# A change to a kernel

A Trainium2 kernel in Tile. Each change is traced through the code before it is run; then its result is given, and at the end why.

## The reference

~~~python
import numpy as np
def setup_inputs():
    batch, n_heads, seq, head_dim = 8, 12, 1024, 64
    return {
        "attn_weights": np.random.randn(batch, n_heads, seq, seq).astype(np.float32),
        "v": np.random.randn(batch, n_heads, seq, head_dim).astype(np.float32),
    }
def reference(attn_weights: np.ndarray, v: np.ndarray) -> np.ndarray:
    return np.einsum('bhqs,bhsd->bhqd', attn_weights, v).astype(np.float32)
import numpy as _np_drawn
_drawn = setup_inputs
def setup_inputs():
    _np_drawn.random.seed(5946337)
    return _drawn()
~~~

## The kernel

This version passes the check below.

~~~python
from contextlib import ExitStack
import concourse.bass as bass
import concourse.tile as tile
from concourse import bass_utils, mybir
from concourse.bass import ds, ts
from concourse._compat import with_exitstack
@with_exitstack
def kernel_body(
    ctx: ExitStack,
    tc: tile.TileContext,
    attn_weights: bass.AP,
    v: bass.AP,
    out: bass.AP,
):
    nc = tc.nc
    fp32 = mybir.dt.float32
    bf16 = mybir.dt.bfloat16
    PE = mybir.EngineType.PE
    B, H, Q, S = attn_weights.shape
    D = v.shape[-1]
    NH = B * H
    P = 128
    VH = 4
    VP = P // VH
    G = Q // VP // 2
    GH = G // 2
    HP = P // 2
    KW = S // (2 * P)
    SB = S // P
    VB = S // VP // SB
    NV = NH // VH
    NU = 2 * NV
    LOOPED = NV - 1
    HELD = 4
    HELD_FROM = LOOPED - HELD
    BY_SYNC = HELD_FROM + 2
    NO = HELD + 2
    pieces_of = {
        NU - 2: [(0, GH), (GH, GH)],
        NU - 1: [(0, 4), (4, 4), (8, 4), (12, 4)],
    }
    attn_q = attn_weights.rearrange("b (hq four) (p r) s -> (b hq) (four p) (r s)", four=VH, p=VP)
    attn_p = attn_weights.rearrange("b (hp two) (p g) s -> (b hp) (two p) (g s)", two=2, p=HP)
    out_q = out.rearrange("b (hq four) (p r) d -> (b hq) (four p) (r d)", four=VH, p=VP)
    out_p = out.rearrange("b (hp two) (p g) d -> (b hp) (two p) g d", two=2, p=HP)
    v_g = v.rearrange("b (hq four) (p r) d -> (b hq) (four p) (r d)", four=VH, p=VP)
    def on_dve(g):
        return g % 8 in (0, 2, 4, 5, 7)
    def count_of(g):
        return sum(on_dve(x) == on_dve(g) for x in range(g + 1))
    PER_DVE = sum(on_dve(g) for g in range(G))
    PER_ACT = G - PER_DVE
    with tc.tile_critical(no_gpsimd_drain=True):
        sem = tc.alloc_semaphore
        sb = lambda name, shape, dt: nc.alloc_sbuf_tensor(name, shape, dt).ap()
        ident = sb("ident", [P, P], fp32)
        spread = sb("spread", [P, VB, P], bf16)
        abf = [sb(f"abf{i}", [P, G, S], bf16) for i in range(2)]
        at = sb("at", [P, G, KW, P, 2], bf16)
        v32 = sb("v32", [P, VB, SB * D], fp32)
        vr = sb("vr", [P, VB, SB * D], bf16)
        vbf = sb("vbf", [P, SB, VH, D], bf16)
        ot = sb("ot", [P, GH, P], fp32)
        osb = [sb(f"osb{i}", [P, 2 * G, D], fp32) for i in range(NO)]
        osb_last = [sb(f"osb_last{i}", [P, G, D], fp32) for i in range(2)]
        bank = [nc.alloc_psum_tensor(f"bank{i}", [P, 512], fp32).ap() for i in range(8)]
        pt = [b.rearrange("p (k j) -> p k j", k=KW) for b in bank[:4]]
        po = bank[4:6]
        px = bank[6:8]
        s_abf = [sem(f"s_abf{i}") for i in range(2)]
        s_piece = {
            (n, k): (s_abf[n % 2], 16 * (n // 2 + 1)) if k == 0 else (sem(f"s_piece{n}_{k}"), 16)
            for n in pieces_of
            for k in range(len(pieces_of[n]))
        }
        s_v0, s_v = sem("s_v0"), sem("s_v")
        s_osb = [sem(f"s_osb{i}") for i in range(NO)]
        s_end = sem("s_end")
        s_t = {True: sem("s_t_dve"), False: sem("s_t_act")}
        s_sp = [sem("s_sp_dve"), sem("s_sp_act")]
        s_m = [sem("s_m_dve"), sem("s_m_act")]
        s_back = sem("s_back")
        s_cp = [sem(f"s_cp{g}") for g in range(G - 4)]
        s_last = [sem("s_last_dve"), sem("s_last_act")]
        s_ot = [sem(f"s_ot{h}") for h in range(2)]
        s_vbf = [sem(f"s_vbf{h}") for h in range(2)]
        s_out, s_fin = sem("s_out"), [sem("s_fin0"), sem("s_fin1")]
        s_memset, s_const, s_vr = sem("s_memset"), sem("s_const"), sem("s_vr")
        pe = nc.tensor
        def transpose_g(a, g, n):
            if g >= 4:
                pe.wait_ge(s_cp[g - 4], n)
            words = a[:, g].bitcast(fp32).rearrange("p (c k) -> p k c", k=KW)
            for k in range(KW):
                last = pe.matmul(
                    out=pt[g % 4][:, k],
                    lhsT=words[:, k],
                    rhs=ident,
                    is_transpose=True,
                    start=(k == 0),
                    stop=(k == KW - 1),
                )
            last.then_inc(s_t[on_dve(g)])
        def spread_v(heads, banks):
            for h, ps in zip(heads, banks):
                rows = ds(h * VP, VP)
                for b in range(VB):
                    last = pe.matmul(
                        out=ps,
                        lhsT=spread[rows, b],
                        rhs=vr[rows, b],
                        start=(b == 0),
                        stop=(b == VB - 1),
                    )
                last.then_inc(s_sp[h % 2])
        def transpose_back():
            for k in range(2):
                for j in range(4):
                    last = pe.matmul(
                        out=px[k][:, ds(j * P, P)],
                        lhsT=ot[:, 4 * k + j],
                        rhs=ident,
                        is_transpose=True,
                        start=(j == 0),
                        stop=(j == 3),
                    )
                last.then_inc(s_back)
        def multiply(outs, h, half, np_, col):
            n = 0
            for kw in range(KW):
                for par in range(2):
                    last = pe.matmul(
                        out=outs,
                        lhsT=vbf[:, 2 * kw + par, h],
                        rhs=at[:, ds(half * GH, GH), kw, ds(col * np_, np_), par],
                        start=(n == 0),
                        stop=(n == SB - 1),
                    )
                    n += 1
            return last
        def wait_both(s, n):
            for x in s:
                pe.wait_ge(x, n)
        def pe_unit(i, n, loaded, it):
            pe.wait_ge(*loaded)
            for g in range(G):
                transpose_g(abf[i], g, n)
            wait_both(s_ot, n)
            if i == 0:
                pe.wait_ge(s_vr, it)
                spread_v(range(VH), po + px)
                wait_both(s_vbf, it * 2)
            transpose_back()
            wait_both(s_last, n)
            for hp in range(2):
                for h in range(2):
                    for half in range(2):
                        outs = po[hp][ds(half * D, D), ds(h * GH * VP, GH * VP)]
                        last = multiply(outs, 2 * hp + h, half, VP, 2 * hp + h)
                last.then_inc(s_m[hp])
        def pair_half(t, half):
            for h in range(2):
                last = multiply(po[h][ds(half * D, D)], 2 * t + h, half, HP, h)
                if half == 1:
                    last.then_inc(s_m[h])
        pe.wait_ge(s_const, 1 + VH)
        with nc.Fori(1, LOOPED + 1, 1, engines=(PE,)) as it:
            loaded = pe.snap(it * 16)
            second = pe.snap(it * 2)
            first = pe.snap(second - 1)
            pe_unit(0, first, (s_abf[0], loaded), it)
            pe_unit(1, second, (s_abf[1], loaded), it)
        for t in range(2):
            n = NU - 2 + t
            starts = {g0: k for k, (g0, gn) in enumerate(pieces_of[n])}
            for g in range(G):
                if g in starts:
                    pe.wait_ge(*s_piece[n, starts[g]])
                if t == 1 and g == 12:
                    wait_both(s_vbf, n + 1)
                    pair_half(t, 0)
                transpose_g(abf[t], g, n + 1)
                if g == (G - 1 if t == 0 else 3):
                    wait_both(s_ot, n + 1)
                    if t == 0:
                        pe.wait_ge(s_vr, NV)
                    spread_v((2 * t, 2 * t + 1), po)
                    transpose_back()
            if t == 0:
                wait_both(s_vbf, n + 1)
            wait_both(s_last, n + 1)
            for half in range(t, 2):
                pair_half(t, half)
        wait_both(s_ot, NU + 1)
        transpose_back()
        def engine(dve):
            eng = nc.vector if dve else nc.scalar
            copy = nc.vector.tensor_copy if dve else nc.scalar.copy
            per = PER_DVE if dve else PER_ACT
            e = 0 if dve else 1
            spreads = 0
            def spread_copy(h, ps):
                nonlocal spreads
                spreads += 1
                eng.wait_ge(s_sp[e], spreads)
                copy(
                    out=vbf[:, :, h], in_=ps.rearrange("p (k d) -> p k d", k=SB)
                ).then_inc(s_vbf[e])
            def back_copy(n, k):
                if n < NU - 2:
                    if n % 2 == 0 and k == 0 and n // 2 >= NO:
                        eng.wait_ge(s_osb[n // 2 % NO], 16 * (n // 2 // NO))
                    rows = osb[n // 2 % NO][:, ds(n % 2 * G, G)]
                else:
                    rows = osb_last[n % 2]
                halves = rows.rearrange("p (half j) d -> p half j d", half=2)
                eng.wait_ge(s_back, 2 * (n + 1) + k + 1)
                return copy(
                    out=halves[:, :, ds(4 * k, 4)].rearrange("p half j d -> p j half d"),
                    in_=px[k].rearrange("p (j half d) -> p j half d", half=2, d=D),
                )
            def middle(n):
                if n < NU - 2:
                    if n % 2 == 0:
                        spread_copy(e, po[e])
                        spread_copy(2 + e, px[e])
                else:
                    spread_copy(2 * (n % 2) + e, po[e])
                if not dve and n > 0:
                    back_copy(n - 1, 0)
                    back_copy(n - 1, 1).then_inc(s_out)
            for n in range(NU):
                for g in range(G):
                    if on_dve(g) == dve:
                        eng.wait_ge(s_t[dve], n * per + count_of(g))
                        ins = copy(
                            out=at[:, g].rearrange("c k j two -> c (k j two)"),
                            in_=bank[g % 4].bitcast(bf16),
                        )
                        if g < G - 4:
                            ins.then_inc(s_cp[g])
                        elif g == (G - 1 if dve else G - 2):
                            ins.then_inc(s_last[e])
                    if g == 3 and n == NU - 1:
                        middle(n)
                if n < NU - 1:
                    middle(n)
                eng.wait_ge(s_m[e], n + 1)
                if n < NU - 2:
                    o = ot.rearrange("c j (h p) -> c h j p", h=VH)[:, ds(2 * e, 2)]
                    x = po[e].rearrange("c (h j p) -> c h j p", h=2, j=GH)
                else:
                    o = ot.rearrange("c j (h p) -> c h j p", h=2)[:, e]
                    x = po[e].rearrange("c (j p) -> c j p", j=GH)
                copy(out=o, in_=x).then_inc(s_ot[e])
            back_copy(NU - 1, 1 - e).then_inc(s_fin[1 - e])
        nc.vector.memset(ident, 0.0).then_inc(s_memset)
        nc.vector.memset(spread, 0.0).then_inc(s_memset)
        for h in range(2):
            nc.vector.memset(ot[:, :, ds(h * HP, HP)], 0.0).then_inc(s_ot[h])
        nc.vector.wait_ge(s_v0, 16)
        nc.vector.tensor_copy(out=vr, in_=v32).then_inc(s_vr)
        engine(True)
        engine(False)
        pool = nc.gpsimd
        def load_attn(n):
            for k, (g0, gn) in enumerate(pieces_of.get(n, [(0, G)])):
                if n < NU - 2:
                    in_ = attn_q[n // 2][:, ds(n % 2 * G * S, G * S)]
                else:
                    in_ = attn_p[n][:, ds(g0 * S, gn * S)]
                pool.dma_start(
                    out=abf[n % 2][:, ds(g0, gn)].rearrange("p g s -> p (g s)"), in_=in_
                ).then_inc(s_abf[n % 2] if k == 0 else s_piece[n, k][0], 16)
        def load_v(iv):
            pool.dma_start(
                out=vr.rearrange("p b x -> p (b x)"), in_=v_g[iv]
            ).then_inc(s_v, 16)
        def store(q, by_sync=False):
            eng = nc.sync if by_sync else pool
            eng.wait_ge(s_out, 2 * q + 2)
            eng.dma_start(
                out=out_q[q],
                in_=osb[q % NO].rearrange("p r d -> p (r d)"),
                **({} if by_sync else {"single_packet": True}),
            ).then_inc(s_end if by_sync else s_osb[q % NO], 16)
        load_attn(0)
        load_attn(1)
        pool.wait_ge(s_memset, 2)
        pool.affine_select(
            out=ident,
            in_=ident,
            compare_op=mybir.AluOpType.not_equal,
            fill=1.0,
            base=0,
            pattern=[[-1, P]],
            channel_multiplier=1,
        ).then_inc(s_const)
        for h in range(VH):
            pool.wait_ge(s_const, h + 1)
            pool.affine_select(
                out=spread[ds(h * VP, VP)],
                in_=spread[ds(h * VP, VP)],
                compare_op=mybir.AluOpType.not_equal,
                fill=1.0,
                base=0,
                pattern=[[1, VB], [-1, P]],
                channel_multiplier=VB,
            ).then_inc(s_const)
        for n in range(NU - 2):
            pool.wait_ge(s_t[True], (n + 1) * PER_DVE)
            load_attn(n + 2)
            if n % 2 == 0:
                q = n // 2
                for s in s_sp:
                    pool.wait_ge(s, 2 * q + 2)
                load_v(q + 1)
                if 0 < q <= HELD_FROM:
                    store(q - 1)
        for q in range(HELD_FROM, BY_SYNC):
            store(q)
        pool.drain()
        nc.sync.dma_start(out=v32.rearrange("p b x -> p (b x)"), in_=v_g[0]).then_inc(s_v0, 16)
        for iv in range(1, NV):
            nc.sync.wait_ge(s_v, 16 * iv)
            nc.sync.sem_inc(s_vr)
        nc.sync.wait_ge(*s_piece[NU - 1, len(pieces_of[NU - 1]) - 1])
        for q in range(BY_SYNC, LOOPED):
            store(q, by_sync=True)
        nc.sync.wait_ge(s_out, NU - 1)
        nc.sync.dma_start(out=out_p[NU - 2], in_=osb_last[0]).then_inc(s_end, 16)
        for k in range(2):
            nc.sync.wait_ge(s_fin[k], 1)
            gs = [x.rearrange("p (half g) d -> p half g d", half=2)[:, :, ds(4 * k, 4)]
                  for x in (out_p[NU - 1], osb_last[1])]
            nc.sync.dma_start(out=gs[0], in_=gs[1]).then_inc(s_end, 16)
        for q in range(BY_SYNC - NO, BY_SYNC):
            nc.sync.wait_ge(s_osb[q % NO], 16 * (q // NO + 1))
        nc.sync.wait_ge(s_end, 16 * (LOOPED - BY_SYNC + 3))
_INS = ['attn_weights', 'v']
_OUTS = [((8, 12, 1024, 64), 'float32')]
def kernel(**inputs):
    import numpy as _np
    import concourse.bacc as _bacc
    import concourse.tile as _tile
    from concourse import mybir as _mybir
    from concourse.bass_utils import run_bass_kernel_spmd as _run
    nc = _bacc.Bacc("TRN2", target_bir_lowering=False, num_devices=1)
    arrays, args = {}, []
    for name in _INS:
        a = _np.ascontiguousarray(inputs[name])
        if a.dtype.kind in "iu":
            a = a.astype(_np.int64)
        arrays[f"in_{name}_dram"] = a
        args.append(nc.dram_tensor(f"in_{name}_dram", a.shape, _mybir.dt.from_np(a.dtype), kind="ExternalInput").ap())
    for i, (shape, dtype) in enumerate(_OUTS):
        dt = _mybir.dt.from_np(_np.dtype(dtype))
        args.append(nc.dram_tensor(f"out_{i}_dram", shape, dt, kind="ExternalOutput").ap())
    with _tile.TileContext(nc) as tc:
        kernel_body(tc, *args)
    r = _run(nc, [arrays], core_ids=[0])
    got = tuple(r.results[0][f"out_{i}_dram"] for i in range(len(_OUTS)))
    return got[0]
~~~

## The check

Each version is built for the chip and then run in the instruction-level simulator with its race detector on. The run must end, and the outputs must be finite and agree with the reference within bounds. A version can fail by a data race, a semaphore race, a deadlock, NaN or inf, wrong values, a read of memory that it has not written, or a refusal by the build. The simulator fills memory that was never written with NaN and refuses most reads of bytes that still belong to an earlier tile. Tile gives a tile its slot at its first write; tiles of one tag take their slots in the order in which the code first writes them, while other ready work may be reordered; a deadlock over slots is found when the kernel is built. The race detector takes semaphore waits and drains, with what follows from them, as order. Queue order serves between TensorE's matmuls and transposes, except in the row-tile case below; on another engine it does not order a compute instruction's write after an earlier compute instruction's read, whatever the distance. It also counts as data races, when nothing orders them, two engines on one PSUM bank and 32-partition quadrant, reads included; two matmuls from different row tiles of one tiling mode into one bank and quadrant; and two Pool instructions in which different Q7 cores both read or both write the same 16 partitions, the cores being counted from each operand's start partition. A wait on an engine's compute instruction covers its earlier compute instructions. Most reads of SBUF or PSUM bytes last written under another tensor's name are refused, padding included.

## Change 1, to the kernel above

~~~diff
--- before.py
+++ after.py
@@ -15,7 +15,7 @@
     nc = tc.nc
     fp32 = mybir.dt.float32
     bf16 = mybir.dt.bfloat16
-    PE = mybir.EngineType.PE
+    PE, DVE, ACT = (getattr(mybir.EngineType, x) for x in ("PE", "DVE", "Activation"))
     B, H, Q, S = attn_weights.shape
     D = v.shape[-1]
     NH = B * H
@@ -34,11 +34,14 @@
     HELD = 4
     HELD_FROM = LOOPED - HELD
     BY_SYNC = HELD_FROM + 2
-    NO = HELD + 2
+    BY_EIGHTS = HELD_FROM // 2
+    NO = 2 + LOOPED - 2 * BY_EIGHTS
     pieces_of = {
         NU - 2: [(0, GH), (GH, GH)],
-        NU - 1: [(0, 4), (4, 4), (8, 4), (12, 4)],
+        NU - 1: [(0, 4), (4, 4), (8, 4), (12, 2), (14, 2)],
     }
+    def slot(q):
+        return q % 2 if q < 2 * BY_EIGHTS else q - 2 * BY_EIGHTS + 2
     attn_q = attn_weights.rearrange("b (hq four) (p r) s -> (b hq) (four p) (r s)", four=VH, p=VP)
     attn_p = attn_weights.rearrange("b (hp two) (p g) s -> (b hp) (two p) (g s)", two=2, p=HP)
     out_q = out.rearrange("b (hq four) (p r) d -> (b hq) (four p) (r d)", four=VH, p=VP)
@@ -86,6 +89,7 @@
         s_vbf = [sem(f"s_vbf{h}") for h in range(2)]
         s_out, s_fin = sem("s_out"), [sem("s_fin0"), sem("s_fin1")]
         s_memset, s_const, s_vr = sem("s_memset"), sem("s_const"), sem("s_vr")
+        s_free = sem("s_free")
         pe = nc.tensor
         def transpose_g(a, g, n):
             if g >= 4:
@@ -113,26 +117,26 @@
                         stop=(b == VB - 1),
                     )
                 last.then_inc(s_sp[h % 2])
-        def transpose_back():
-            for k in range(2):
-                for j in range(4):
+        def transpose_back(parts=((0, 4, px[0]), (4, 4, px[1]))):
+            for j0, jn, ps in parts:
+                for j in range(jn):
                     last = pe.matmul(
-                        out=px[k][:, ds(j * P, P)],
-                        lhsT=ot[:, 4 * k + j],
+                        out=ps[:, ds(j * P, P)],
+                        lhsT=ot[:, j0 + j],
                         rhs=ident,
                         is_transpose=True,
                         start=(j == 0),
-                        stop=(j == 3),
+                        stop=(j == jn - 1),
                     )
                 last.then_inc(s_back)
-        def multiply(outs, h, half, np_, col):
+        def multiply(outs, h, half, np_, col, j0=0, jn=GH):
             n = 0
             for kw in range(KW):
                 for par in range(2):
                     last = pe.matmul(
                         out=outs,
                         lhsT=vbf[:, 2 * kw + par, h],
-                        rhs=at[:, ds(half * GH, GH), kw, ds(col * np_, np_), par],
+                        rhs=at[:, ds(half * GH + j0, jn), kw, ds(col * np_, np_), par],
                         start=(n == 0),
                         stop=(n == SB - 1),
                     )
@@ -158,11 +162,12 @@
                         outs = po[hp][ds(half * D, D), ds(h * GH * VP, GH * VP)]
                         last = multiply(outs, 2 * hp + h, half, VP, 2 * hp + h)
                 last.then_inc(s_m[hp])
-        def pair_half(t, half):
+        def multiply_pair(t, j0, jn):
             for h in range(2):
-                last = multiply(po[h][ds(half * D, D)], 2 * t + h, half, HP, h)
-                if half == 1:
-                    last.then_inc(s_m[h])
+                for half in range(2):
+                    outs = po[h][ds(half * D, D), ds(j0 * HP, jn * HP)]
+                    last = multiply(outs, 2 * t + h, half, HP, h, j0, jn)
+                last.then_inc(s_m[h])
         pe.wait_ge(s_const, 1 + VH)
         with nc.Fori(1, LOOPED + 1, 1, engines=(PE,)) as it:
             loaded = pe.snap(it * 16)
@@ -174,11 +179,12 @@
             n = NU - 2 + t
             starts = {g0: k for k, (g0, gn) in enumerate(pieces_of[n])}
             for g in range(G):
+                if t == 1 and g == 12:
+                    wait_both(s_vbf, n + 1)
+                    wait_both(s_cp[10:12], n + 1)
+                    multiply_pair(t, 0, 4)
                 if g in starts:
                     pe.wait_ge(*s_piece[n, starts[g]])
-                if t == 1 and g == 12:
-                    wait_both(s_vbf, n + 1)
-                    pair_half(t, 0)
                 transpose_g(abf[t], g, n + 1)
                 if g == (G - 1 if t == 0 else 3):
                     wait_both(s_ot, n + 1)
@@ -188,72 +194,100 @@
                     transpose_back()
             if t == 0:
                 wait_both(s_vbf, n + 1)
-            wait_both(s_last, n + 1)
-            for half in range(t, 2):
-                pair_half(t, half)
+                wait_both(s_last, n + 1)
+                multiply_pair(t, 0, GH)
         wait_both(s_ot, NU + 1)
-        transpose_back()
+        transpose_back([(0, 4, px[0])])
+        wait_both(s_last, NU)
+        multiply_pair(1, 4, 4)
+        wait_both(s_ot, NU + 2)
+        transpose_back([(4, 2, px[1]), (6, 2, bank[0])])
         def engine(dve):
             eng = nc.vector if dve else nc.scalar
             copy = nc.vector.tensor_copy if dve else nc.scalar.copy
             per = PER_DVE if dve else PER_ACT
             e = 0 if dve else 1
-            spreads = 0
-            def spread_copy(h, ps):
-                nonlocal spreads
-                spreads += 1
-                eng.wait_ge(s_sp[e], spreads)
+            def spread_copy(h, ps, count):
+                eng.wait_ge(s_sp[e], count)
                 copy(
                     out=vbf[:, :, h], in_=ps.rearrange("p (k d) -> p k d", k=SB)
                 ).then_inc(s_vbf[e])
-            def back_copy(n, k):
+            def back_copy(rows, j0, jn, ps, count):
+                eng.wait_ge(s_back, count)
+                return copy(
+                    out=rows.rearrange("p (half j) d -> p j half d", half=2)[:, ds(j0, jn)],
+                    in_=ps[:, ds(0, jn * P)].rearrange("p (j half d) -> p j half d", half=2, d=D),
+                )
+            def rows_of(n):
                 if n < NU - 2:
-                    if n % 2 == 0 and k == 0 and n // 2 >= NO:
-                        eng.wait_ge(s_osb[n // 2 % NO], 16 * (n // 2 // NO))
-                    rows = osb[n // 2 % NO][:, ds(n % 2 * G, G)]
-                else:
-                    rows = osb_last[n % 2]
-                halves = rows.rearrange("p (half j) d -> p half j d", half=2)
-                eng.wait_ge(s_back, 2 * (n + 1) + k + 1)
-                return copy(
-                    out=halves[:, :, ds(4 * k, 4)].rearrange("p half j d -> p j half d"),
-                    in_=px[k].rearrange("p (j half d) -> p j half d", half=2, d=D),
+                    return osb[slot(n // 2)][:, ds(n % 2 * G, G)]
+                return osb_last[n % 2]
+            def back_copies(rows, count, free=None):
+                if free is not None:
+                    eng.wait_ge(s_free, free)
+                for k in range(2):
+                    last = back_copy(rows, 4 * k, 4, px[k], count + k + 1)
+                last.then_inc(s_out)
+            def copy_g(g, count):
+                eng.wait_ge(s_t[dve], count)
+                ins = copy(
+                    out=at[:, g].rearrange("c k j two -> c (k j two)"),
+                    in_=bank[g % 4].bitcast(bf16),
                 )
-            def middle(n):
-                if n < NU - 2:
-                    if n % 2 == 0:
-                        spread_copy(e, po[e])
-                        spread_copy(2 + e, px[e])
-                else:
-                    spread_copy(2 * (n % 2) + e, po[e])
-                if not dve and n > 0:
-                    back_copy(n - 1, 0)
-                    back_copy(n - 1, 1).then_inc(s_out)
-            for n in range(NU):
-                for g in range(G):
-                    if on_dve(g) == dve:
-                        eng.wait_ge(s_t[dve], n * per + count_of(g))
-                        ins = copy(
-                            out=at[:, g].rearrange("c k j two -> c (k j two)"),
-                            in_=bank[g % 4].bitcast(bf16),
-                        )
-                        if g < G - 4:
-                            ins.then_inc(s_cp[g])
-                        elif g == (G - 1 if dve else G - 2):
-                            ins.then_inc(s_last[e])
-                    if g == 3 and n == NU - 1:
-                        middle(n)
-                if n < NU - 1:
-                    middle(n)
-                eng.wait_ge(s_m[e], n + 1)
-                if n < NU - 2:
-                    o = ot.rearrange("c j (h p) -> c h j p", h=VH)[:, ds(2 * e, 2)]
-                    x = po[e].rearrange("c (h j p) -> c h j p", h=2, j=GH)
-                else:
-                    o = ot.rearrange("c j (h p) -> c h j p", h=2)[:, e]
-                    x = po[e].rearrange("c (j p) -> c j p", j=GH)
-                copy(out=o, in_=x).then_inc(s_ot[e])
-            back_copy(NU - 1, 1 - e).then_inc(s_fin[1 - e])
+                if g < G - 4:
+                    ins.then_inc(s_cp[g])
+                elif g == (G - 1 if dve else G - 2):
+                    ins.then_inc(s_last[e])
+            def product_four(count):
+                eng.wait_ge(s_m[e], count)
+                copy(
+                    out=ot.rearrange("c j (h p) -> c h j p", h=VH)[:, ds(2 * e, 2)],
+                    in_=po[e].rearrange("c (h j p) -> c h j p", h=2, j=GH),
+                ).then_inc(s_ot[e])
+            def product_pair(j0, jn, count):
+                eng.wait_ge(s_m[e], count)
+                copy(
+                    out=ot.rearrange("c j (h p) -> c h j p", h=2)[:, e, ds(j0, jn)],
+                    in_=po[e].rearrange("c (j p) -> c j p", j=GH)[:, ds(j0, jn)],
+                ).then_inc(s_ot[e])
+            mine = [g for g in range(G) if on_dve(g) == dve]
+            def unit(n, base, rows, free):
+                of_t, of_sp, of_back, of_m = base
+                for g in mine:
+                    copy_g(g, of_t + (n * per + count_of(g)))
+                if n % 2 == 0:
+                    spread_copy(e, po[e], of_sp + (n + 1))
+                    spread_copy(2 + e, px[e], of_sp + (n + 2))
+                if not dve:
+                    back_copies(rows, of_back + 2 * n, free)
+                product_four(of_m + (n + 1))
+            un, iters = (2, LOOPED) if dve else (4, BY_EIGHTS)
+            with nc.Fori(1, iters + 1, 1, engines=(DVE if dve else ACT,)) as it:
+                base = [eng.snap(it * (un * k) - un * k) for k in (per, 1, 2, 1)]
+                of_free = None if dve else eng.snap(it * 2 - 2)
+                for n in range(un):
+                    rows = osb[(n - 1) // 2 % 2][:, ds((n - 1) % 2 * G, G)]
+                    unit(n, base, rows, of_free + (n + 1) // 2 if n % 2 == 1 and not dve else None)
+            for n in range(un * iters, NU - 2):
+                unit(n, (0, 0, 0, 0), rows_of(n - 1), None)
+            for t in range(2):
+                n = NU - 2 + t
+                for g in mine:
+                    if t == 1 and g >= 12 and mine[mine.index(g) - 1] < 12:
+                        product_pair(0, 4, n + 1)
+                    copy_g(g, n * per + count_of(g))
+                    last = mine[-1] if t == 0 else [x for x in mine if x < 4][-1]
+                    if g == last:
+                        spread_copy(2 * t + e, po[e], n + 1)
+                        if not dve:
+                            back_copies(rows_of(n - 1), 2 * n)
+                if t == 0:
+                    product_pair(0, GH, n + 1)
+            if not dve:
+                back_copy(rows_of(NU - 1), 0, 4, px[0], 2 * NU + 1).then_inc(s_fin[0])
+            product_pair(4, 4, NU + 1)
+            ps = px[1] if dve else bank[0]
+            back_copy(rows_of(NU - 1), 4 + 2 * e, 2, ps, 2 * NU + 2 + e).then_inc(s_fin[1])
         nc.vector.memset(ident, 0.0).then_inc(s_memset)
         nc.vector.memset(spread, 0.0).then_inc(s_memset)
         for h in range(2):
@@ -278,12 +312,12 @@
             ).then_inc(s_v, 16)
         def store(q, by_sync=False):
             eng = nc.sync if by_sync else pool
-            eng.wait_ge(s_out, 2 * q + 2)
+            eng.wait_ge(s_out, 2 * q + 3)
             eng.dma_start(
                 out=out_q[q],
-                in_=osb[q % NO].rearrange("p r d -> p (r d)"),
+                in_=osb[slot(q)].rearrange("p r d -> p (r d)"),
                 **({} if by_sync else {"single_packet": True}),
-            ).then_inc(s_end if by_sync else s_osb[q % NO], 16)
+            ).then_inc(s_end if by_sync else s_osb[slot(q)], 16)
         load_attn(0)
         load_attn(1)
         pool.wait_ge(s_memset, 2)
@@ -321,21 +355,25 @@
             store(q)
         pool.drain()
         nc.sync.dma_start(out=v32.rearrange("p b x -> p (b x)"), in_=v_g[0]).then_inc(s_v0, 16)
-        for iv in range(1, NV):
-            nc.sync.wait_ge(s_v, 16 * iv)
+        nc.sync.sem_inc(s_free, 2)
+        for q in range(LOOPED):
+            nc.sync.wait_ge(s_v, 16 * (q + 1))
             nc.sync.sem_inc(s_vr)
+            if 0 < q <= 2 * (BY_EIGHTS - 1):
+                nc.sync.wait_ge(s_osb[slot(q - 1)], 16 * ((q - 1) // 2 + 1))
+                nc.sync.sem_inc(s_free)
         nc.sync.wait_ge(*s_piece[NU - 1, len(pieces_of[NU - 1]) - 1])
         for q in range(BY_SYNC, LOOPED):
             store(q, by_sync=True)
-        nc.sync.wait_ge(s_out, NU - 1)
+        nc.sync.wait_ge(s_out, NU)
         nc.sync.dma_start(out=out_p[NU - 2], in_=osb_last[0]).then_inc(s_end, 16)
         for k in range(2):
-            nc.sync.wait_ge(s_fin[k], 1)
+            nc.sync.wait_ge(s_fin[k], k + 1)
             gs = [x.rearrange("p (half g) d -> p half g d", half=2)[:, :, ds(4 * k, 4)]
                   for x in (out_p[NU - 1], osb_last[1])]
             nc.sync.dma_start(out=gs[0], in_=gs[1]).then_inc(s_end, 16)
-        for q in range(BY_SYNC - NO, BY_SYNC):
-            nc.sync.wait_ge(s_osb[q % NO], 16 * (q // NO + 1))
+        for q in range(2 * BY_EIGHTS - 2, BY_SYNC):
+            nc.sync.wait_ge(s_osb[slot(q)], 16 * BY_EIGHTS if q < 2 * BY_EIGHTS else 16)
         nc.sync.wait_ge(s_end, 16 * (LOOPED - BY_SYNC + 3))
 _INS = ['attn_weights', 'v']
 _OUTS = [((8, 12, 1024, 64), 'float32')]
~~~

### Trace

1. Hunks in order.
- Engine names DVE and ACT are added.
- `BY_EIGHTS`, `NO` and `slot(q)` change the slots of `osb`; unit 47's last piece is split in two.
- `s_free` is added.
- `transpose_back` takes parts; `multiply` takes j0 and jn.
- `pair_half` becomes `multiply_pair`.
- The PE tail is reordered and uses `bank[0]` at the end.
- `engine` gets hardware loops on DVE and ACT, and `back_copies` now runs at unit 0.
- `store` waits for `2 * q + 3` and uses `slot(q)`.
- Sync signals `s_free`; the final waits change.

2. Constants: G=16, GH=8, NV=24, NU=48, LOOPED=23, HELD_FROM=19, BY_SYNC=21, BY_EIGHTS=9, NO=2+23-18=7. `slot` gives q%2 for q<18, and 2..6 for q=18..22, so seven buffers suffice. SBUF per partition: 120320 bytes for ident through ot, 57344 for `osb`, 8192 for `osb_last`, 185856 in all. The Trainium skill's SBUF page gives about 208 KiB usable, so it fits.

3. Do the loops cover the units? DVE: 23 trips of 2 units, 0..45. ACT: 9 trips of 4, 0..35, then 36..45 unrolled, then 46 and 47 from `for t in range(2)`. Bases are `it * (un * k) - un * k` with k = per, 1, 2, 1. For ACT (per=6), trip 1 gives 0,0,0,0; trip 5 gives 96,16,32,16, which is unit 16's 16*6, 16, 2*16, 16; trip 9 gives 192,32,64,32. For DVE (per=10), trip 23 gives 440,44,88,44, which is unit 44. Spreads add two per parity every two units, so of_sp + n+1 and n+2 are right on even n. The counts agree.

4. Unit 0 now runs `back_copies(rows, of_back + 2 * n, free)`. What does it read? PE passes `wait_both(s_ot, 1)`, met by the two memsets that zero all of `ot`, and transposes it into px, making s_back 2. ACT waits for 1 and 2 and copies finite zeros. The rows are osb[(-1)//2 % 2] = osb[1], second half. Unit 3's result overwrites them at n=0 of trip 2, after an s_back wait; PE had waited for ACT's s_ot, which covers the zero write. On later trips the same rows hold unit 4*it-5, the previous trip's last unit, as needed. The added copy therefore fixes a start value and damages nothing.

5. `s_out` now reaches n+1 in unit n. Unit 2q+1 is copied back in unit 2q+2, so `2 * q + 3` is its count. Store 22 needs 47, reached at t=0; `osb_last[0]` is filled at t=1, count 48=NU, which sync waits for. Both close.

6. Can ACT overwrite an `osb` slot still being stored? The first half of q is written on n=1 or 3 with the wait `of_free + (n + 1) // 2`, which is q+1. Trip 1 waits for 1 and 2, given by `sem_inc(s_free, 2)`. Trip 2, q=2, waits for 3: sync's step q=1 adds it after `s_osb[0]` reaches 16. Trip 9, q=17, waits for 18: sync's step 16 adds the sixteenth unit increment after `s_osb[1]` reaches 128, store 15. The second half follows behind the same wait. q=18..22 own fresh slots. Stores 0 and 2 share s_osb[0], but store 2 depends on ACT's write, which depends on sync having passed store 0's full 16. The DMA page's danger of two transfers filling one count is therefore absent.

7. Does sync's mixed loop form a cycle? For a middle trip q=8: pool issues load 18, waits for s_sp 18, issues load_v(9), then store(7) waits for s_out 17, from ACT in unit 16. ACT's unit 15 needed s_free 8, store 5, issued much earlier. Sync's step 8 takes load_v(9), raises s_vr, then waits for store 7, already reachable. ACT's unit 17 wants s_free 9, which comes from sync's step 7 and store 6, issued at q=7. Unit 18 needs s_vr 10, sync's step 8, whose predecessor waited for store 6. No edge returns. The next load_v cannot raise s_v before sync reads it, because its s_sp count needs the spread gated by s_vr.

8. PE tail, t=0, n=46. s_ot 47 holds (memset plus 46 units), s_vr 24 holds (vector plus 23). `spread_v` gives s_sp 47, then s_back 94. ACT copies after g=14: spread 47, back 93 and 94. `multiply_pair(0, 0, 8)` raises s_m to 47 per head after both halves. The halves start at partitions 0 and 64, different quadrants, so neither `start` clears the other's bits.

9. t=1, n=47. At g=3 PE waits for s_ot 48, spreads heads 2 and 3 into po (s_sp 48), then s_back 96. DVE copies its spread after g=2, ACT after g=3. At g=12 PE waits for s_vbf 48 and `s_cp[10:12]`. `multiply_pair(1, 0, 4)` reads at groups 0..3 and 8..11. DVE owns 0, 2, 8, 10; ACT owns 1, 3, 9, 11. Group 10 is DVE's last and 11 ACT's last of these, so both completions cover the rest. Could the engines stall before them? `product_pair(0, 4, 48)` comes before DVE's g=12 and ACT's g=14, after these copies, and PE issues the multiply before transposing 12. There is no cycle.

10. Split pieces: starts are 0,4,8,12,14; semaphore keys (47,3) and (47,4) exist by comprehension, and `load_attn` uses the same list. PE waits at 12 and 14, sync on the last one.

11. Final chain. Products give s_ot 49, PE transposes j=0..3 into px[0], s_back 97. ACT emptied px[0] of unit 46 before its product, so s_ot covers it. PE waits for s_last 48, then writes po columns 256..511. Does `start` lose columns 0..255? The PSUM page says it clears bits, not data, and those columns were already copied under s_ot 49, which also keeps readers out of the banks. at groups 4..7 and 12..15 are covered by s_last. s_m is 49, `product_pair(4, 4, NU + 1)` gives s_ot 50.

12. Last transposes: j=4,5 into px[1], s_back 98; j=6,7 into bank[0], s_back 99. Is bank[0] still being read? Its last reader is DVE's g=12 copy, covered by s_last[0] from g=15. DVE reads px[1] at 98, ACT reads bank[0] at 99, each only 256 written columns; PE writes a different bank meanwhile. ACT's px[0] read may overlap PE's po, px[1] or bank[0] writes, all other banks.

13. Output: s_fin[0] gets 1 (j 0..3), s_fin[1] gets 2 (j 4,5 and 6,7); sync waits `k + 1`. Final s_osb waits: q=16,17 at 144 (nine stores each), 18..20 at 16. s_end is 5*16: stores 21 and 22, osb_last[0], two halves. All agree.

14. Legality: moving operands are 4 by 64 = 256 columns, the outputs fp32 in one bank; DVE and ACT write 4-byte or SBUF data as before. Whether `sem_inc` takes a count of 2 and how `Fori` handles DVE and ACT rests on builder code; the printed PE loop has the same form with expression waits.

15. No fault was found. The riskiest new accesses are bank[0] reused at the end, closed by `wait_both(s_last, NU)`, and the two-slot `osb`, closed by the s_free wait of q+1. The forecast is a pass, with leftover doubt on the builder's handling of the new loops.

Verdict before the run: it passes the check (chance of passing: 88 in 100).

### Result

The version passed the check. It also gave the right result on a Trainium2 chip.

## Why change 1 passed

A near version failed with a data race:

~~~text
PsumBankConflict: PSUM bank conflict (core 0): Activation READ(bank7) and the earlier DVE READ(bank7) both use PSUM bank 7, partitions 0-31, and nothing orders them: the earlier instruction is DVE instruction #583 and engine Activation is only synchronized with DVE instructions through #582.
Prior Instruction I-866 : DVE TensorCopy wait:S[s_back]>=98 out=[dt.float32@osb_last1_set+256:[[1024, 128], [1, 256]]] in=[dt.float32@bank7_set:[[512, 128], [128, 4], [1, 64]]]  update:S[s_fin1]++1
Current Instruction I-1277 : ACT TensorCopy wait:S[s_back]>=98 out=[dt.float32@osb_last1_set+768:[[1024, 128], [1, 256]]] in=[dt.float32@bank7_set+64:[[512, 128], [128, 4], [1, 64]]]  update:S[s_fin1]++1
~~~

From that version to this one (the hunks that bear on the fault; one other is left out):

~~~diff
--- before.py
+++ after.py
@@ -118,14 +118,14 @@
                     )
                 last.then_inc(s_sp[h % 2])
-        def transpose_back(parts=(0, 1)):
-            for k in parts:
-                for j in range(4):
+        def transpose_back(parts=((0, 4, px[0]), (4, 4, px[1]))):
+            for j0, jn, ps in parts:
+                for j in range(jn):
                     last = pe.matmul(
-                        out=px[k][:, ds(j * P, P)],
-                        lhsT=ot[:, 4 * k + j],
+                        out=ps[:, ds(j * P, P)],
+                        lhsT=ot[:, j0 + j],
                         rhs=ident,
                         is_transpose=True,
                         start=(j == 0),
-                        stop=(j == 3),
+                        stop=(j == jn - 1),
                     )
                 last.then_inc(s_back)
@@ -198,9 +198,9 @@
                 multiply_pair(t, 0, GH)
         wait_both(s_ot, NU + 1)
-        transpose_back((0,))
+        transpose_back([(0, 4, px[0])])
         wait_both(s_last, NU)
         multiply_pair(1, 4, 4)
         wait_both(s_ot, NU + 2)
-        transpose_back((1,))
+        transpose_back([(4, 2, px[1]), (6, 2, bank[0])])
         def engine(dve):
             eng = nc.vector if dve else nc.scalar
@@ -213,11 +213,10 @@
                     out=vbf[:, :, h], in_=ps.rearrange("p (k d) -> p k d", k=SB)
                 ).then_inc(s_vbf[e])
-            def back_copy(rows, k, count, half=None):
+            def back_copy(rows, j0, jn, ps, count):
                 eng.wait_ge(s_back, count)
-                to = rows.rearrange("p (half j) d -> p j half d", half=2)[:, ds(4 * k, 4)]
-                from_ = px[k].rearrange("p (j half d) -> p j half d", half=2, d=D)
-                if half is not None:
-                    to, from_ = to[:, :, half], from_[:, :, half]
-                return copy(out=to, in_=from_)
+                return copy(
+                    out=rows.rearrange("p (half j) d -> p j half d", half=2)[:, ds(j0, jn)],
+                    in_=ps[:, ds(0, jn * P)].rearrange("p (j half d) -> p j half d", half=2, d=D),
+                )
             def rows_of(n):
                 if n < NU - 2:
@@ -286,7 +285,8 @@
                     product_pair(0, GH, n + 1)
             if not dve:
-                back_copy(rows_of(NU - 1), 0, 2 * NU + 1).then_inc(s_fin[0])
+                back_copy(rows_of(NU - 1), 0, 4, px[0], 2 * NU + 1).then_inc(s_fin[0])
             product_pair(4, 4, NU + 1)
-            back_copy(rows_of(NU - 1), 1, 2 * NU + 2, half=e).then_inc(s_fin[1])
+            ps = px[1] if dve else bank[0]
+            back_copy(rows_of(NU - 1), 4 + 2 * e, 2, ps, 2 * NU + 2 + e).then_inc(s_fin[1])
         nc.vector.memset(ident, 0.0).then_inc(s_memset)
         nc.vector.memset(spread, 0.0).then_inc(s_memset)
~~~

The easiest place to break is the last evacuation, where DVE and Activation each copy part of the final transposes with nothing ordering one against the other. `ps = px[1] if dve else bank[0]` keeps them in separate PSUM banks. PE fills them through `transpose_back([(4, 2, px[1]), (6, 2, bank[0])])`, and the copies wait for `s_back` 98 and 99.

In the near version both engines called `back_copy(rows_of(NU - 1), 1, 2 * NU + 2, half=e)`. Both waited for `s_back` 98 and read bank7, which is `px[1]`, at column offsets 0 and 64. The message names that pair, I-866 on DVE and I-1277 on Activation. Disjoint columns do not help: the check's rule and the PSUM page both count two engines on one bank and quadrant, reads included. The page measured ScalarE-read against VectorE-read as a collision on trn2. No chip run of the near version is shown.

Reusing `bank[0]` is safe because its last reader is DVE's copy of g=12. DVE's `s_last` increment at g=15 follows that copy, and PE executes `wait_both(s_last, NU)` before writing the bank. `px[1]` is free because Activation's unit 46 copies precede its product, which PE awaits through `s_ot`.

The trace in hindsight. The forecast was right. Step 12 decided it: DVE reads `px[1]` at 98, ACT reads `bank[0]` at 99, with `s_last` freeing `bank[0]`.

Step 12 is false in "ACT's px[0] read may overlap PE's po, px[1] or bank[0] writes". That read precedes ACT's `product_pair(4, 4, NU + 1)`, and PE waits for `s_ot` 50 before writing `px[1]` or `bank[0]`. Only the `po` writes can overlap it.

Step 14 is false in "moving operands are 4 by 64 = 256 columns" as a general count. `multiply_pair(t, 0, GH)` at t=0 streams 8 by 64 = 512, still one bank.

Step 14 left builder code open; the pass settles that `sem_inc(s_free, 2)` and the DVE and ACT `Fori` loops are accepted.

To carry over. When a change splits the evacuation of one PSUM result between VectorE and ScalarE, check that the halves lie in different banks or quadrants, or that something orders the two copies, since disjoint columns and two reads still collide when nothing orders them. If a further bank is borrowed for this, find its last reader and the wait that covers it.
